# A change to a kernel

A Trainium2 kernel in Tile for eight cores. Each change is traced through the code before it is run; then its result is given, and at the end why.

## The inputs

From the reference program:

~~~python
D_MODEL = 1024
BATCH = 1
SEQ = 2048
DEPTH = 1
N_MIXERS = 4
EPS = 1e-6
CONV_WIDTH = 31
HGRN_EXPAND = 128
HGRN_HEADS = D_MODEL // HGRN_EXPAND
HGRN_CHUNK = 64
POOL_WINDOWS = (2, 4, 8, 16)
POOL_GROUPS = len(POOL_WINDOWS)
POOL_DIM = D_MODEL // POOL_GROUPS
SB_HEADS = 16
SB_HEAD_DIM = D_MODEL // SB_HEADS
SB_BLOCK = 128
MOE_GROUPS = 4
MOE_EXPERTS_PER_GROUP = 8
MOE_EXPERTS = MOE_GROUPS * MOE_EXPERTS_PER_GROUP
MOE_TOP_K = 2
MOE_HIDDEN = D_MODEL // 2
MOE_BLOCK = 128
kernel_name = "hybrid_interleaved_conv_hgrn2_pool_stickbreak_hmoe"
_drawn_inputs = setup_float32
def setup_float32(seed: int = 0) -> dict:
    key = jax.random.key(0)
    ks = iter(jax.random.split(key, 40))
    def nrm(shape, scale):
        return jax.random.normal(next(ks), shape, jnp.float32) * scale
    D = D_MODEL
    NA, NB, NC, ND = (_n_layers_of(m) for m in range(N_MIXERS))
    inv = D ** -0.5
    E, F = MOE_EXPERTS, MOE_HIDDEN
    return {
        "x": nrm((BATCH, SEQ, D), 1.0),
        "c": nrm((BATCH, D), 1.0),
        "ada_w": nrm((DEPTH, D, 6 * D), 0.5 * inv),
        "ada_b": nrm((DEPTH, 6 * D), 0.02),
        "norm_mix_g": 1.0 + nrm((DEPTH, D), 0.05),
        "norm_ffn_g": 1.0 + nrm((DEPTH, D), 0.05),
        "final_g": 1.0 + nrm((D,), 0.05),
        "conv_w_in": nrm((NA, D, 2 * D), inv),
        "conv_b_in": nrm((NA, 2 * D), 0.02),
        "conv_w_dw": nrm((NA, CONV_WIDTH, D), CONV_WIDTH ** -0.5),
        "conv_b_dw": nrm((NA, D), 0.02),
        "conv_ln_g": 1.0 + nrm((NA, D), 0.05),
        "conv_ln_b": nrm((NA, D), 0.02),
        "conv_w_out": nrm((NA, D, D), inv),
        "hgrn_w_in": nrm((NB, D, 4 * D), inv),
        "hgrn_lb_logits": nrm((DEPTH, D), 0.5),
        "hgrn_norm_g": 1.0 + nrm((NB, D), 0.05),
        "hgrn_w_out": nrm((NB, D, D), inv),
        "pool_w": nrm((NC, POOL_GROUPS, POOL_DIM, POOL_DIM), POOL_DIM ** -0.5),
        "pool_b": nrm((NC, D), 0.02),
        "pool_scale": 1.0 + nrm((NC, D), 0.1),
        "sb_w_qkv": nrm((ND, D, 3 * D), inv),
        "sb_w_out": nrm((ND, D, D), inv),
        "moe_w_rg": nrm((DEPTH, D, MOE_GROUPS), inv),
        "moe_b_rg": nrm((DEPTH, MOE_GROUPS), 0.01),
        "moe_w_re": nrm((DEPTH, D, E), inv),
        "moe_b_re": nrm((DEPTH, E), 0.01),
        "moe_w_gate": nrm((DEPTH, E, D, F), inv),
        "moe_w_up": nrm((DEPTH, E, D, F), inv),
        "moe_w_down": nrm((DEPTH, E, F, D), F ** -0.5),
    }
def setup_float32(seed=0):
    import zlib
    import numpy as np
    out = dict(_drawn_inputs(seed))
    spreads = {}
    factors = {'ada_b': 2.886,
     'norm_mix_g': 4.592,
     'norm_ffn_g': 3.051,
     'conv_b_in': 8.0,
     'conv_b_dw': 7.935,
     'conv_ln_g': 4.365,
     'conv_ln_b': 8.0,
     'moe_b_rg': 8.0,
     'moe_b_re': 8.0}
    for name, (base, spread) in spreads.items():
        noise = np.random.default_rng([zlib.crc32(name.encode()), seed]).standard_normal(out[name].shape)
        drawn = base * np.exp(spread * noise) if base else spread * noise
        out[name] = __import__('jax').numpy.asarray(drawn.astype(out[name].dtype))
    for name, factor in factors.items():
        out[name] = (out[name] * factor).astype(out[name].dtype)
    return out
def setup_inputs():
    return {k: jnp.asarray(v).astype(jnp.bfloat16) for k, v in setup_float32(0).items()}
~~~

## The kernel

This version passes the check below. Parts that the changes do not touch are left out, as marked.

~~~python
import numpy as np
from concourse import mybir
import concourse.bass as bass
from concourse.libnrt import PhysicalAddress, get_dma_mask_from_physical, logical_to_physical_core_id
BF = mybir.dt.bfloat16
F32 = mybir.dt.float32
F16 = mybir.dt.float16
I32 = mybir.dt.int32
U32 = mybir.dt.uint32
AX = ("core_a", "core_b", "hbm")
ALU = mybir.AluOpType
AF = mybir.ActivationFunctionType
GROUP = [list(range(8))]
EPS = 1e-6
NEG = -1e30
def input_shard_spec():
    return {"ada_w": (None, None, AX)}
def kernel(tc, ins, outs):
    nc = tc.nc
    out = outs[0]
    V, S, G, T = nc.vector, nc.scalar, nc.gpsimd, nc.tensor
    pid = nc.partition_id()
# ... lines 23 to 29 left out
    hbuf = nc.dram_tensor("hbuf", [2048, 1024], BF)
    ybuf = nc.dram_tensor("ybuf", [2048, 1024], BF)
    rbuf = nc.dram_tensor("rbuf", [2048, 1024], BF)
    ubuf = nc.dram_tensor("ubuf", [1024, 292], F16)
    keep = tc.sbuf_pool(name="keep", bufs=1)
    kp = keep.__enter__()
    def kt(shape, dt, name):
        return kp.tile(shape, dt, name=name)
# ... lines 38 to 56 left out
    V.memset(mhalf[:], -0.5)
    def rsqrt(ap):
        G.tensor_tensor(ap, ap, mhalf[:, 0:ap.shape[-1]], ALU.pow)
    W = []
# ... lines 61 to 70 left out
    VT = kt([128, 128], F32, "VT")
# ... lines 72 to 76 left out
    SL = [kt([128, 512], F16, f"sl{i}") for i in range(2)]
    ysb = [kt([128, 1024], BF, f"ysb{i}") for i in range(6)]
    zz = kt([128, 512], BF, "zz")
# ... lines 80 to 84 left out
    wob = r1p.tile([128, 8, 1024], BF, name="wob")
    wo = wob[:].bitcast(F16)
    yT = r1p.tile([128, 8, 256], F16, name="yT")
    r2 = tc.sbuf_pool(name="r2", bufs=1, side="right")
    r2p = r2.__enter__()
    win = r2p.tile([128, 8, 2048], BF, name="win")
    hT = r2p.tile([128, 8, 289], F16, name="hT")
    U = r2p.tile([128, 8, 292], F16, name="U")
    U4 = r2p.tile([128, 8, 4, 284], F16, name="U4")
    wdT = r2p.tile([128, 8, 32], BF, name="wdT")
    wS = r2p.tile([128, 4, 8, 8], BF, name="wS")
    i4 = r2p.tile([128, 32], BF, name="i4")
    g1h = r2p.tile([128, 1024], F16, name="g1h")
    D = r2p.tile([128, 8, 4, 8, 32], BF, name="D")
# ... lines 99 to 102 left out
    ada = cp.tile([128, 8, 768], BF, name="ada")
    vrow = cp.tile([128, 128], BF, name="vrow")
    xh = cp.tile([32, 1024], BF, name="xh")
    wdr = cp.tile([31, 1024], BF, name="wdr")
# ... lines 107 to 111 left out
    for n, cnt in vecs:
        off[n] = r0
        r0 += cnt
    def load_vec(n, q):
        ap = ins[n]
        src = ap[:] if len(ap.shape) == 1 else ap[0, :]
        cnt = dict(vecs)[n]
        q.dma_start(out=vrow[off[n]:off[n] + cnt, :], in_=src.rearrange("(k p) -> k p", p=128))
    crow = cp.tile([8, 128], BF, name="crow")
    hoff = ((pid + 7) % 8) * 256 + 224
    def load_ada(h):
        nc.sync.dma_start(out=ada[:, 4 * h:4 * h + 4, :],
                          in_=ins["ada_w"][0, 512 * h:512 * h + 512, :].rearrange("(k p) f -> p k f", p=128))
# ... lines 125 to 135 left out
    w_in = ins["conv_w_in"][0]
    def load_win(c):
        for half in range(2):
            c0 = half * 1024 + c * 256
            nc.sync.dma_start(out=win[:, :, c0:c0 + 256], in_=w_in[:, c0:c0 + 256].rearrange("(k p) f -> p k f", p=128))
    load_win(0)
    def load_w(g, n):
        src = ins[("moe_w_gate", "moe_w_up", "moe_w_down")[n]]
        nc.sync.dma_start(out=W[g][n][:], in_=src[0, bass.ds(pid + g * 8, 1), :, :].rearrange("a (k p) f -> p (a k) f", p=128))
    def rowcast(halves, items):
        for n, dst in items:
            for h in range(2):
                for kk in range(4):
                    k = 4 * h + kk
                    for x, src in enumerate((bhi, blo)):
                        T.matmul(halves[h][:, kk * 128:(kk + 1) * 128], src[:, n, k:k + 1].to_broadcast([128, 128]), id16[:],
                                 start=(x == 0), stop=(x == 1))
                S.activation(dst[:, h * 512:(h + 1) * 512], halves[h], AF.Copy)
    with tc.psum_pool(name="psA", bufs=1) as pp:
        pm = pp.tile([128, 2, 512], F32, name="pm")
        pcv = pp.tile([128, 256], BF, name="pcv")
        T.transpose(pcv[:, 128:136], crow[:], idb[0:8, 0:8])
        cT = cp.tile([128, 8], F32, name="cT")
        V.tensor_copy(cT[:], pcv[:, 128:136])
        sg = cp.tile([128, 8], F32, name="csg")
        S.activation(sg[:], cT[:], AF.Sigmoid)
        cs = cp.tile([128, 8], F32, name="cs")
        V.tensor_tensor(cs[:], cT[:], sg[:], ALU.mult)
        chl = cp.tile([128, 8, 2], F16, name="chl")
# ... lines 165 to 171 left out
        mymod = cp.tile([128, 6], F32, name="mymod")
        V.tensor_reduce(mymod[:], pm[:, :, 0:12].rearrange("p h (t n) -> p t h n", n=2), mybir.AxisListType.XY, ALU.add)
        amod = cp.tile([128, 8, 6], F32, name="amod")
# ... lines 175 to 179 left out
        nc.sync.dma_start(out=wr[:, :, 4:36], in_=ins["moe_w_re"][0].rearrange("(k p) f -> p k f", p=128))
        nc.sync.dma_start(out=br[:, 0:4], in_=ins["moe_b_rg"][:, :])
        nc.sync.dma_start(out=br[:, 4:36], in_=ins["moe_b_re"][:, :])
        pw = pp.tile([128, 8, 32], BF, name="pwd")
        for k in range(8):
# ... lines 185 to 187 left out
        ss = cp.tile([128, 3], F32, name="ss")
        V.memset(ss[:], 1.0)
        jk = cp.tile([128, 1024], BF, name="jkp")
# ... lines 191 to 193 left out
        rs = cp.tile([128, 3], F32, name="rs")
        V.tensor_scalar(rs[:], ss[:], 1.0 / 1024, EPS, ALU.mult, ALU.add)
        rsqrt(rs[:])
        xs = cp.tile([128, 3, 1024], F16, name="xs")
        V.tensor_scalar(xs[:, 0, :], xo[:, 0, :], rs[:, 0:1], None, ALU.mult)
        S.activation(xs[:, 1, :], xo[:, 1, :], AF.Copy, scale=rs[:, 1:2])
        V.tensor_scalar(xs[0:32, 2, :], xh[:], rs[0:32, 2:3], None, ALU.mult)
        for t_ in [zz] + SL + ysb:
            tc.keep_in_program_order(V.memset(t_[:], 0.0))
        px = [pp.tile([128, 2, 512], F16, name=f"px{kk}") for kk in range(4)]
        for k in range(8):
# ... lines 205 to 210 left out
        for n in range(8):
            T.matmul(pm[:, 0, :], id16[:], xs[:, n % 2, 0:512], start=True, stop=True)
        with tc.collective(replica_groups=GROUP, shared_outs=[amod[:]], sems=1) as cc:
            cc.remote_dma_broadcast_einops(amod[:], mymod[:], remote_sem=cc.sems[0], repeat="R p f -> S p R f")
            cc.wait_inc(cc.sems[0], 16, acquire=[amod[:]])
        V.tensor_tensor(modT[:], amod[:].rearrange("p r f -> p (r f)"), VT[:, off["ada_b"]:off["ada_b"] + 48], ALU.add)
        sh1, sc1, g1, sh2, sc2, g2 = [modT[:, 8 * s:8 * s + 8] for s in range(6)]
        A1 = cp.tile([128, 8], F32, name="A1")
# ... lines 219 to 226 left out
        fgc = VT[:, off["final_g"]:off["final_g"] + 8]
        for n, src in enumerate((g1, A2[:], sh2, g2, fgc)):
            V.tensor_copy(bcol[:, n, :], src)
        V.tensor_copy(bhi[:], bcol[:])
        V.tensor_tensor(blo[:], bcol[:], bhi[:], ALU.subtract)
# ... lines 232 to 239 left out
        for k in range(8):
            (V if k in (0, 1, 3) else G).tensor_tensor(
                D[:, k], i4[:, None, None, :].to_broadcast([128, 4, 8, 32]), wS[:, :, k, :, None].to_broadcast([128, 4, 8, 32]), ALU.mult)
    r3.__exit__(None, None, None)
    r4 = tc.sbuf_pool(name="r4", bufs=1, side="right")
    r4p = r4.__enter__()
    y16 = r4p.tile([128, 8, 256], F16, name="y16")
    ysq = r4p.tile([128, 8, 256], BF, name="ysq")
    rl = r4p.tile([128, 2, 2, 128], F16, name="rl")
    st = r4p.tile([128, 4, 2], F32, name="st")
    z16 = r4p.tile([128, 128], F16, name="z16")
    V.memset(z16[:], 0.0)
    wk = r4p
    bin_ = VT[:, off["conv_b_in"]:off["conv_b_in"] + 16]
    psC = tc.psum_pool(name="psC", bufs=1)
    ppc = psC.__enter__()
    Y = [ppc.tile([128, 2, 256], F32, name=f"Y{i}") for i in range(4)]
    wk2p = tc.sbuf_pool(name="wk2", bufs=2, side="right")
    wk2 = wk2p.__enter__()
    units = [Y[u % 4][:, u // 4, :] for u in range(8)]
    bdw, lng, lnb = [VT[:, off[n]:off[n] + 8] for n in ("conv_b_dw", "conv_ln_g", "conv_ln_b")]
    def conv(u):
        for m_ in range(8):
            for i in range(4):
                T.matmul(units[u][32 * i:32 * i + 32, :], D[:, u, i, m_, :], U4[:, u, i, 4 * m_:4 * m_ + 256],
                         start=(m_ == 0), stop=(m_ == 7), tile_position=(0, 32 * i))
        V.tensor_scalar(y16[:, u, :], units[u], bdw[:, u:u + 1], None, ALU.add)
        S.activation(ysq[:, u, :], units[u], AF.Square, bias=bdw[:, u:u + 1])
    with tc.psum_pool(name="psB", bufs=2) as pp:
        for ct in range(8):
            pa = pp.tile([128, 289], F32, name="pa")
            pg = pp.tile([128, 289], F32, name="pg")
            for ps, c0 in ((pg, 1024), (pa, 0)):
                for k in range(8):
                    T.matmul(ps[:], win[:, k, c0 + ct * 128:c0 + (ct + 1) * 128], hT[:, k, :], start=(k == 0), stop=(k == 7))
            bb = wk2.tile([128, 2], F32, name="bb")
            V.tensor_tensor(bb[:, 1:2], pg[:, 288:289], bin_[:, 8 + ct:9 + ct], ALU.add)
            sgt = wk2.tile([128, 288], F32, name="sgt")
            S.activation(sgt[:], pg[:, 0:288], AF.Sigmoid, bias=bb[:, 1:2])
            V.tensor_tensor(bb[:, 0:1], pa[:, 288:289], bin_[:, ct:ct + 1], ALU.add)
            V.scalar_tensor_tensor(U[:, ct, 0:288], pa[:, 0:288], bb[:, 0:1], sgt[:], ALU.add, ALU.mult)
            V.tensor_scalar(U[:, ct, 0:32], U[:, ct, 0:32], pidt[:, 1:2], None, ALU.mult)
            nc.sync.dma_start(out=ubuf[ct * 128:ct * 128 + 128, :], in_=U[:, ct, :])
            if ct in (1, 3, 5, 6, 7):
                c0 = ct - 1 if ct < 6 else ct
                for s_ in range(4):
                    q = G if ct < 6 else (nc.sync, nc.scalar)[s_ % 2]
                    q.dma_start(out=U4[32 * s_:32 * s_ + 32, c0:ct + 1, :, :].rearrange("c k i x -> c (k i) x"),
                                      in_=ubuf[c0 * 128:ct * 128 + 128, s_ + 2:s_ + 286].rearrange("(k c) x -> c k x", c=32))
            if ct == 1:
                rowcast([Y[n][:].rearrange("p a b -> p (a b)") for n in (2, 3)], ((0, g1h),))
            if 2 <= ct < 6:
                for k in (2 * ct - 4, 2 * ct - 3):
                    tc.keep_in_program_order(V.tensor_tensor(wo[:, k, :], wob[:, k, :], g1h[:], ALU.mult))
            if ct >= 3:
                conv(ct - 3)
    V.tensor_copy(W[0][0][0:1, 0, 0:8], U4[0:1, 7, 0, 0:8])
    for g in range(2):
        for n in range(3):
            load_w(g, n)
    with tc.psum_pool(name="psD", bufs=1) as pp:
        pst = pp.tile([128, 4], F32, name="pst")
        plt = pp.tile([128, 2, 2, 128], F32, name="pln")
        RC = [pp.tile([128, 512], F32, name=f"rc{i}") for i in range(2)]
        T.matmul(pst[:], z16[:], ones16[:, 0:4], start=True, stop=False)
        def stats(u):
            for t in range(2):
                for x, (src, one) in enumerate(((y16, ones16), (ysq, onesb))):
                    T.matmul(pst[:, 2 * x + t:2 * x + t + 1], src[:, u, t * 128:(t + 1) * 128], one[:, 0:1], start=False,
                             stop=(u == 7 and x == 1 and t == 1))
        for u in range(4):
            stats(u)
        conv(5)
        stats(4)
        rowcast([r_[:] for r_ in RC], ((1, A2b), (2, B2b)))
        tc.keep_in_program_order(V.tensor_copy(wr32[:], wr[:]))
        tc.keep_in_program_order(V.tensor_copy(br32[:], br[:]))
        tc.keep_in_program_order(V.tensor_tensor(wrA[:], wr32[:], A2[:, :, None].to_broadcast([128, 8, 36]), ALU.mult))
        T.matmul(RC[0][:, 0:36], ones32[0:1, :], br32[:], start=True, stop=False)
        for k in range(8):
            T.matmul(RC[0][:, 0:36], bcol[:, 2, k:k + 1].to_broadcast([128, 128]), wr32[:, k, :], start=False, stop=(k == 7))
        tc.keep_in_program_order(V.tensor_copy(browb[:], RC[0][:, 0:36]))
        for u in range(6, 8):
            conv(u)
# ... lines 324 to 330 left out
        V.tensor_tensor(st[:, 2, :], st[:, 1, :], st[:, 2, :], ALU.subtract)
        V.tensor_scalar(st[:, 2, :], st[:, 2, :], 0.0, EPS, ALU.max, ALU.add)
        rsqrt(st[:, 2, :])
        V.scalar_tensor_tensor(st[:, 3, :], st[:, 0, :], -1.0, st[:, 2, :], ALU.mult, ALU.mult)
        for t in range(2):
            dl = wk2.tile([128, 2, 128], F32, name="dl")
# ... lines 337 to 342 left out
        for t in range(2):
            c = slice(128 * t, 128 * t + 128)
            zc = wk2.tile([128, 8, 128], F16, name="zc")
            tc.keep_in_program_order(V.tensor_tensor(zc[:], y16[:, :, c], rl[:, t, 0:1, :].to_broadcast([128, 8, 128]), ALU.mult))
            tc.keep_in_program_order(V.tensor_tensor(zc[:], zc[:], rl[:, t, 1:2, :].to_broadcast([128, 8, 128]), ALU.add))
            for u in range(8):
                S.activation(yT[:, u, c], zc[:, u, :], AF.Silu, scale=lng[:, u:u + 1], bias=lnb[:, u:u + 1])
# ... lines 350 to 352 left out
    r2.__exit__(None, None, None)
    late = tc.sbuf_pool(name="late", bufs=1, side="right")
    lp = late.__enter__()
    x2 = lp.tile([128, 2, 1024], F32, name="x2")
    hi = lp.tile([128, 2, 1024], BF, name="hi")
    for g in range(2, 4):
        W[g] = [lp.tile([128, 8, 512], BF, name=f"wg{g}"), lp.tile([128, 8, 512], BF, name=f"wu{g}"), lp.tile([128, 4, 1024], BF, name=f"wd{g}")]
    for n in range(3):
        load_w(2, n)
    wpool = tc.sbuf_pool(name="work", bufs=2, side="right")
    wk = wpool.__enter__()
    aroute = kt([128, 8, 2, 4], F32, "aroute")
    route = kt([128, 2, 4], F32, "route")
    wgt = kt([128, 2, 2], F32, "wgt")
    iota4 = kt([128, 8], F32, "iota4")
    G.iota(iota4[:], [[1, 8]], base=0, channel_multiplier=0, allow_small_or_imprecise_dtypes=True)
    junk2 = wk.tile([128, 1024], BF, name="junk2")
    gp = wk.tile([128, 2, 8], F32, name="gp")
    V.memset(gp[:], NEG)
    V.memset(route[:], 0.0)
    with tc.psum_pool(name="psE", bufs=1) as pp, \
            tc.collective(replica_groups=GROUP, shared_outs=[hbuf[:, :], aroute[:]], sems=2) as cc:
        po = [[pp.tile([128, 512], F32, name=f"po{i}{n}") for n in range(2)] for i in range(2)]
        s2s = [wk.tile([128, 1], F32, name="s2") for _ in range(2)]
        def normed(i):
            h2 = wk.tile([128, 1024], F32, name="h2")
            for n in range(2):
                c = slice(n * 512, (n + 1) * 512)
                tc.keep_in_program_order(V.scalar_tensor_tensor(h2[:, c], po[i][n][:], s2s[i][:], A2b[:, c], ALU.mult, ALU.mult))
                tc.keep_in_program_order(V.tensor_tensor(hi[:, i, c], h2[:, c], B2b[:, c], ALU.add))
            cc.remote_dma_broadcast_einops(hbuf[:, :].rearrange("(R i p) f -> i p R f", R=8, p=128)[i], hi[:, i, :],
                                           remote_sem=cc.sems[0], repeat="R p f -> S p R f")
        for i in range(2):
# ... lines 386 to 390 left out
        hlT = [wk.tile([128, 8, 128], F32, name="hlT") for _ in range(2)]
        plt = pp.tile([128, 2, 36], F32, name="pl")
        pl = [plt[:, i, :] for i in range(2)]
        for i in range(2):
            sq = wk.tile([128, 2], F32, name="sq")
# ... lines 396 to 403 left out
            for n in range(2):
                pt = pp.tile([128, 4, 128], F32, name=f"pt{(2 * i + n) % 3}")
# ... lines 406 to 415 left out
        L = wk.tile([128, 2, 36], F32, name="L")
# ... lines 417 to 419 left out
        gm = wk.tile([128, 2, 8], F32, name="gm")
        gi = wk.tile([128, 2, 8], U32, name="gi")
# ... lines 422 to 426 left out
        oh = wk.tile([128, 2, 4], F32, name="oh")
        V.tensor_tensor(oh[:], iota4[:, None, 0:4].to_broadcast([128, 2, 4]), route[:, :, 0:1].to_broadcast([128, 2, 4]), ALU.is_equal)
        ing4 = wk.tile([128, 2, 4, 8], F32, name="ing4")
        V.tensor_tensor(ing4[:], L[:, :, 4:36].rearrange("p i (g e) -> p i g e", g=4), oh[:, :, :, None].to_broadcast([128, 2, 4, 8]), ALU.mult)
        ing = wk.tile([128, 2, 8], F32, name="ing")
        V.tensor_reduce(ing[:], ing4[:].rearrange("p i g e -> p i e g"), mybir.AxisListType.X, ALU.add)
        v8 = wk.tile([128, 2, 8], F32, name="v8")
        i8 = wk.tile([128, 2, 8], U32, name="i8")
# ... lines 435 to 442 left out
        dd = wk.tile([128, 2, 6], F32, name="dd")
        tc.keep_in_program_order(V.tensor_tensor(dd[:, :, 0:4], gp[:, :, 0:4], gm[:, :, 0:1].to_broadcast([128, 2, 4]), ALU.subtract))
        V.tensor_tensor(dd[:, :, 4], v8[:, :, 0], v8[:, :, 1], ALU.subtract)
        V.tensor_tensor(dd[:, :, 5], v8[:, :, 1], v8[:, :, 0], ALU.subtract)
        sp = wk.tile([128, 2, 6], F32, name="sp")
        sn = wk.tile([128, 2, 4], F32, name="sn")
# ... lines 449 to 453 left out
        se = wk.tile([128, 2, 1], F32, name="se")
        V.tensor_reduce(se[:], sn[:], mybir.AxisListType.X, ALU.add)
        V.reciprocal(se[:], se[:])
        for i in range(2):
            V.tensor_scalar(wgt[:, i, :], sp[:, i, 4:6], se[:, i, :], 0.5, ALU.mult, ALU.mult)
        cc.wait_inc(cc.sems[1], 16, acquire=[aroute[:]])
        cc.wait_inc(cc.sems[0], 32, acquire=[hbuf[:, :]])
    wpool.__exit__(None, None, None)
    r1.__exit__(None, None, None)
    mpool = tc.sbuf_pool(name="moe", bufs=1)
    mp = mpool.__enter__()
    xg = mp.tile([128, 12, 1024], BF, name="xg")
    xsT = [mp.tile([128, 8, 512], BF, name=f"xsT{i}") for i in range(2)]
    hid = [mp.tile([128, 4, 512], BF, name=f"hid{i}") for i in range(2)]
    g2b, fgb = lp.tile([128, 1024], F32, name="g2b"), A2b
    psG = tc.psum_pool(name="psG", bufs=1)
    psg = psG.__enter__()
    PG = [psg.tile([128, 512], F32, name=f"pgt{i}") for i in range(2)]
    PU = [psg.tile([128, 512], F32, name=f"put{i}") for i in range(2)]
    PD = [psg.tile([128, 512], F32, name=f"pdt{i}") for i in range(2)]
    S.activation(hid[0][0:1, 0, 0:8], zz[0:1, 0:8], AF.Silu)
    io128 = kt([128, 128], F32, "io128")
    G.iota(io128[:], [[1, 128]], base=0, channel_multiplier=0, allow_small_or_imprecise_dtypes=True)
# ... lines 477 to 483 left out
    G.iota(cofs[:], [[0, 4], [128, 4]], base=0, channel_multiplier=0, allow_small_or_imprecise_dtypes=True)
    rt = aroute[:].rearrange("p r i f -> p (r i) f")
    m = kt([128, 17, 4], F16, "m")
    V.memset(m[:], 0.0)
    pos = kt([128, 16, 4], F32, "pos")
    tot = kt([1, 4], F32, "tot")
    cnt = kt([1, 4, 4], I32, "cnt")
    flag = kt([1, 2], I32, "flag")
    qofs = kt([128, 16], F32, "qofs")
    G.iota(qofs[:], [[128, 8], [0, 2]], base=1, channel_multiplier=0, allow_small_or_imprecise_dtypes=True)
    q1 = kt([128, 16], F32, "q1")
    mf = kt([128, 16, 4], F16, "mf")
    ri = kt([128, 2, 2], I32, "ri")
    gidx = kt([128, 16], I32, "gidx")
    sidx = kt([128, 16], I32, "sidx")
    ipool = tc.sbuf_pool(name="idx", bufs=1)
    ip = ipool.__enter__()
    it = {}
    def itile(shape, dt, name):
        if name not in it:
            it[name] = ip.tile(shape, dt, name=name)
        return it[name]
    def positions(ps):
        mine = itile([128, 16], F16, "mine")
        m2 = itile([128, 16], F16, "m2")
        V.tensor_scalar(mine[:], rt[:, :, 1], pidt[:, 0:1], None, ALU.is_equal)
        V.tensor_scalar(m2[:], rt[:, :, 2], pidt[:, 0:1], None, ALU.is_equal)
        V.tensor_tensor(mine[:], mine[:], m2[:], ALU.add)
        V.tensor_tensor(mf[:], iota4[:, None, 0:4].to_broadcast([128, 16, 4]), rt[:, :, 0:1].to_broadcast([128, 16, 4]), ALU.is_equal)
        V.tensor_tensor(m[:, 0:16, :], mf[:], mine[:, :, None].to_broadcast([128, 16, 4]), ALU.mult)
        pc = ps[:, 0:68].rearrange("p (j g) -> p j g", g=4)
        T.matmul(pc, tri16[:], m[:], start=True, stop=False)
        for j in range(16):
            T.matmul(pc[:, j + 1:17, :], ones16[:], m[:, j:j + 1, :].to_broadcast([128, 16 - j, 4]), start=False, stop=(j == 15))
        V.tensor_copy(pos[:], pc[:, 0:16, :])
        S.activation(tot[:], pc[0:1, 16, :], AF.Copy)
        pq = ps[:, 68:84]
        T.matmul(pq, tri16[:], mine[:], start=True, stop=False)
        T.matmul(pq[:, 1:16:2], ones16[:], mine[:, 0:16:2], start=False, stop=True)
    def sendrows(ps):
        pq = ps[:, 68:84]
        qs = itile([128, 16], F32, "qs")
        V.tensor_tensor(q1[:], pq, qofs[:], ALU.add)
        V.tensor_scalar(qs[:], pq, 128.0, 896.0, ALU.is_ge, ALU.mult)
        V.tensor_tensor(q1[:], q1[:], qs[:], ALU.add)
    def returns(ps):
        eq = itile([128, 2, 2, 8], F32, "eq")
        V.tensor_tensor(eq[:], iota4[:, None, None, :].to_broadcast([128, 2, 2, 8]), route[:, :, 1:3, None].to_broadcast([128, 2, 2, 8]),
                        ALU.is_equal)
        ind = itile([128, 2, 8], F16, "ind")
        V.tensor_tensor(ind[:], eq[:, :, 0, :], eq[:, :, 1, :], ALU.add)
        pr = ps[:, 84:100].rearrange("p (i c) -> p i c", i=2)
        T.matmul(pr, tri16[:], ind[:], start=True, stop=False)
        T.matmul(pr[:, 1, :], ones16[:], ind[:, 0, :], start=False, stop=True)
        V.tensor_tensor(eq[:], eq[:], pr[:, :, None, :].to_broadcast([128, 2, 2, 8]), ALU.mult)
        rp = itile([128, 2, 2], F32, "rp")
        V.tensor_reduce(rp[:], eq[:], mybir.AxisListType.X, ALU.add)
        rq = itile([128, 2, 2], F32, "rq")
        V.tensor_scalar(rq[:], rp[:], 128.0, 896.0, ALU.is_ge, ALU.mult)
        V.scalar_tensor_tensor(rp[:], route[:, :, 1:3], 128.0, rp[:], ALU.mult, ALU.add)
        V.tensor_tensor(rq[:], rq[:], rp[:], ALU.add)
        V.tensor_copy(ri[:], rq[:])
        i8 = itile([128, 16, 8], F16, "i8")
        i9 = itile([128, 16, 8], F16, "i9")
        for t_, f in ((i8, 1), (i9, 2)):
            V.tensor_tensor(t_[:], iota4[:, None, :].to_broadcast([128, 16, 8]), rt[:, :, f:f + 1].to_broadcast([128, 16, 8]), ALU.is_equal)
        V.tensor_tensor(i8[:], i8[:], i9[:], ALU.add)
        pe = itile([128, 16, 4, 8], F16, "pe")
        V.tensor_tensor(pe[:], mf[:, :, :, None].to_broadcast([128, 16, 4, 8]), i8[:, :, None, :].to_broadcast([128, 16, 4, 8]), ALU.mult)
        pn = ps[0:1, 100:356]
        for i in range(2):
            T.matmul(pn.rearrange("p (d x) -> p d x", d=8), ones16[:, 0:1],
                     pe[:].rearrange("p (d i) g c -> p d i (g c)", i=2)[:, :, i, :], start=(i == 0), stop=(i == 1))
        ce = itile([1, 32], F32, "ce")
        cp = itile([1, 64], F32, "cp")
        V.tensor_reduce(ce[:], pn.rearrange("p (d x) -> p x d", d=8), mybir.AxisListType.X, ALU.add)
        V.tensor_reduce(cp[:].rearrange("p (d c) -> p d c", d=8), pn.rearrange("p (d g c) -> p d c g", d=8, g=4), mybir.AxisListType.X, ALU.add)
        fl = itile([1, 2], F32, "fl")
        V.tensor_reduce(fl[:, 0:1], ce[:], mybir.AxisListType.X, ALU.max)
        V.tensor_reduce(fl[:, 1:2], cp[:], mybir.AxisListType.X, ALU.max)
        V.tensor_scalar(fl[:, 0:1], fl[:, 0:1], 512.0, None, ALU.is_gt)
        V.scalar_tensor_tensor(fl[:, 1:2], fl[:, 1:2], 128.0, fl[:, 0:1], ALU.is_gt, ALU.max)
        V.tensor_copy(flag[:], fl[:])
    def build(r, pp):
        mm = itile([128, 16, 4], F32, "mm")
        V.scalar_tensor_tensor(mm[:], pos[:], 512.0 * (r + 1), m[:, 0:16, :], ALU.is_lt, ALU.mult)
        if r:
            V.scalar_tensor_tensor(mm[:], pos[:], 512.0 * r, mm[:], ALU.is_ge, ALU.mult)
        tt = itile([128, 16, 4], F32, "tt")
        V.scalar_tensor_tensor(tt[:], pos[:], -512.0 * r, gofs[:], ALU.add, ALU.add)
        V.tensor_tensor(tt[:], tt[:], mm[:], ALU.mult)
        slot = itile([128, 16], F32, "slot")
        V.tensor_reduce(slot[:], tt[:], mybir.AxisListType.X, ALU.add)
        sloti = itile([128, 16], I32, "sloti")
        V.tensor_scalar(sloti[:], slot[:], -1.0, None, ALU.add)
        hi7 = itile([128, 16], I32, "hi7")
        V.tensor_scalar(hi7[:], sloti[:], 7, None, ALU.logical_shift_right)
        lo7 = itile([128, 16], I32, "lo7")
        V.tensor_scalar(lo7[:], sloti[:], 127, None, ALU.bitwise_and)
        lo7f = itile([128, 16], F32, "lo7f")
        V.tensor_copy(lo7f[:], lo7[:])
        oB = itile([128, 16, 16], F16, "oB")
        V.tensor_tensor(oB[:], io128[:, None, 0:16].to_broadcast([128, 16, 16]), hi7[:, :, None].to_broadcast([128, 16, 16]), ALU.is_equal)
        oBt = itile([128, 16, 2, 16], F16, "oBt")
        for x, v_ in enumerate((tok1, q1)):
            V.tensor_tensor(oBt[:, :, x, :], oB[:], v_[:, :, None].to_broadcast([128, 16, 16]), ALU.mult)
        oA = itile([128, 16, 128], F16, "oA")
        for j in range(16):
            (G if j > 12 else V).tensor_scalar(oA[:, j, :], io16[:], lo7f[:, j:j + 1], None, ALU.is_equal)
        pi = pp.tile([128, 2, 16], F32, name="pi")
        for j in range(16):
            T.matmul(pi[:], oA[:, j, :], oBt[:, j], start=(j == 0), stop=(j == 15))
        V.tensor_scalar(gidx[:], pi[:, 0, :], -1.0, 0.0, ALU.add, ALU.max)
        V.tensor_scalar(sidx[:], pi[:, 1, :], -1.0, None, ALU.add)
        cf = itile([1, 4, 4], F32, "cf")
        tr_ = itile([1, 4], F32, "totr")
        V.tensor_scalar(tr_[:], tot[:], -512.0 * r, None, ALU.add)
        V.tensor_tensor(cf[:], tr_[:, :, None].to_broadcast([1, 4, 4]), cofs[:], ALU.is_gt)
        V.tensor_scalar(cf[:], cf[:], 127.0, 1.0, ALU.mult, ALU.add)
        V.tensor_scalar(cf[:, :, 0], tr_[:], 1.0, 512.0, ALU.max, ALU.min)
        V.tensor_copy(cnt[:], cf[:])
    ENG = ((T, mybir.EngineType.PE), (S, mybir.EngineType.Activation), (V, mybir.EngineType.DVE))
    def chunk(c, src):
        G.indirect_dma_start(xg[:, c % 12, :], None, src[:, :], bass.IndirectOffsetOnAxis(ap=gidx[:, c:c + 1], axis=0))
    def widths(engs):
        for eng, et in engs:
            for g in range(4):
                _, ns = nc.values_load_multi_w_load_instructions(cnt[0:1, g, :], engines=(et,), min_val=1, max_val=512)
                reg = eng.shape_register
                eng.move_shape([reg(4 * g + c) for c in range(4)], [[(1, ns[0])]] + [[(1, n), (128, 4)] for n in ns[1:]])
                if eng is T:
                    eng.move_shape([reg(16 + 3 * g + c) for c in range(3)], [[(1, n)] for n in ns[1:]])
                elif eng is S:
                    eng.move_shape([reg(16 + 2 * g + x) for x in range(2)], [[(1, ns[2]), (w, 8)] for w in (128, 512)])
                else:
                    eng.move_shape([reg(16 + 4 * g + x) for x in range(4)],
                                   [[(1, n), (w, 8)] for n in (ns[1], ns[3]) for w in (128, 512)])
    def experts(pt, key, src):
        sh = lambda ap, eng, i: ap.shape_from_register(eng.shape_register(i))
        ycount = [0]
        def trans(g):
            for c in range(4):
                p_ = pt[c % 2]
                f = (lambda ap: sh(ap, T, 15 + 3 * g + c)) if c else (lambda ap: ap)
                for k in range(8):
                    T.matmul(f(p_[:, k, :]), xg[:, (4 * g + c) % 12, k * 128:(k + 1) * 128], f(idb[:]), start=True, stop=True, is_transpose=True)
                dst = xsT[g % 2][:, :, c * 128:(c + 1) * 128]
                if c % 2:
                    V.tensor_copy(sh(dst, V, 17 + 4 * g + c - 1), sh(p_[:], V, 16 + 4 * g + c - 1))
                elif c:
                    S.activation(sh(dst, S, 17 + 2 * g), sh(p_[:], S, 16 + 2 * g), AF.Copy)
                else:
                    S.activation(dst, p_[:], AF.Copy)
        def gate_up(g):
            for mt in range(4):
                pg, pu, sl = PG[mt % 2], PU[mt % 2], SL[mt % 2]
                for ps, w in ((pg, W[g][0]), (pu, W[g][1])):
                    for k in range(8):
                        T.matmul(sh(ps[:], T, 4 * g), w[:, k, mt * 128:(mt + 1) * 128], sh(xsT[g % 2][:, k, :], T, 4 * g),
                                 start=(k == 0), stop=(k == 7))
                S.activation(sh(sl[:], S, 4 * g), sh(pg[:], S, 4 * g), AF.Silu)
                V.tensor_tensor(hid[g % 2][:, mt, :], pu[:], sl[:], ALU.mult)
        def down(g):
            for c in (3, 2, 1, 0):
                f = (lambda ap, eng: sh(ap, eng, 4 * g + c)) if c else (lambda ap, eng: ap)
                y = ysb[ycount[0] % 6]
                pd = (PD, (PG[0], PU[0]))[c % 2]
                ycount[0] += 1
                for h in range(2):
                    for mt in range(4):
                        T.matmul(f(pd[h][:], T), hid[g % 2][:, mt, c * 128:(c + 1) * 128], f(W[g][2][:, mt, h * 512:(h + 1) * 512], T),
                                 start=(mt == 0), stop=(mt == 3))
                    if h:
                        S.activation(f(y[:, 512:1024], S), f(pd[h][:], S), AF.Copy)
                    else:
                        V.tensor_copy(f(y[:, 0:512], V), f(pd[h][:], V))
                sc = G.indirect_dma_start(hbuf[:, :], bass.IndirectOffsetOnAxis(ap=sidx[:, 4 * g + c:4 * g + c + 1], axis=0), y[:], None,
                                          bounds_check=2047, oob_is_err=False)
                tc.declare_no_dep(sc.ins, group=key, reason="distinct rows")
                tc.add_to_no_dep_group(key, sc.ins)
        trans(0)
        for c in range(12, 16):
            chunk(c, src)
        gate_up(0)
        for g in range(4):
            if g < 3:
                trans(g + 1)
            down(g)
            if g < 3:
                gate_up(g + 1)
    with tc.psum_pool(name="psF", bufs=1) as pp:
        ps = pp.tile([128, 512], F32, name="ps")
        positions(ps)
        sendrows(ps)
        build(0, pp)
        for c in range(12):
            chunk(c, hbuf)
        returns(ps)
        for t_ in PG + PU:
            tc.keep_in_program_order(T.matmul(t_[:], zz[:, 0:128], zz[:], start=True, stop=True))
        for n, dst in ((3, g2b), (4, fgb)):
            for h in range(2):
                for kk in range(4):
                    for x, src in enumerate((bhi, blo)):
                        tc.keep_in_program_order(T.matmul(
                            PD[h][:, kk * 128:(kk + 1) * 128], src[:, n, 4 * h + kk:4 * h + kk + 1].to_broadcast([128, 128]), id16[:],
                            start=(x == 0), stop=(x == 1)))
                S.activation(dst[:, h * 512:(h + 1) * 512], PD[h][:], AF.Copy)
        G.tensor_copy(W[3][0][0:1, 0, 0:8], xg[0:1, 11, 0:8])
        for n in range(3):
            load_w(3, n)
        widths(ENG)
    with tc.psum_pool(name="psH", bufs=1) as pp:
        experts([pp.tile([128, 8, 128], BF, name=f"ptx{i}") for i in range(2)], "sc0", hbuf)
    def back(h):
        r_ = slice(1024 * h, 1024 * h + 1024)
        with tc.collective(replica_groups=GROUP, shared_outs=[rbuf[r_, :]], sems=1) as cc:
            cc.remote_dma_broadcast_einops(rbuf[r_, :].rearrange("(R t) f -> R t f", R=8), hbuf[r_, :], remote_sem=cc.sems[0],
                                           rearrange="R (S t) f -> S R t f")
            cc.wait_inc(cc.sems[0], 16, acquire=[rbuf[r_, :]])
    more = nc.values_load(flag[0:1, 1:2], min_val=0, max_val=1)
    with tc.If(more > 0):
        over = nc.values_load(flag[0:1, 0:1], min_val=0, max_val=1)
        with tc.If(over > 0):
            with tc.collective(replica_groups=GROUP, shared_outs=[ybuf[:, :]], sems=1) as cc:
                for i in range(2):
                    cc.remote_dma_broadcast_einops(ybuf[:, :].rearrange("(R i p) f -> i p R f", R=8, p=128)[i], hi[:, i, :],
                                                   remote_sem=cc.sems[0], repeat="R p f -> S p R f")
                cc.wait_inc(cc.sems[0], 32, acquire=[ybuf[:, :]])
            for r in range(1, 4):
                with tc.psum_pool(name=f"psF{r}", bufs=1) as pp:
                    build(r, pp)
                    for c in range(12):
                        chunk(c, ybuf)
                    widths(ENG)
                with tc.psum_pool(name=f"psH{r}", bufs=1) as pp:
                    experts([pp.tile([128, 8, 128], BF, name=f"ptx{r}{i}") for i in range(2)], f"sc{r}", ybuf)
        back(1)
    ipool.__exit__(None, None, None)
    psG.__exit__(None, None, None)
    mpool.__exit__(None, None, None)
    back(0)
    with tc.sbuf_pool(name="fin", bufs=1, side="right") as fp:
        dw = fp.tile([128, 2, 2, 128], F16, name="dw")
        for i in range(2):
            for n in range(2):
                V.tensor_scalar(dw[:, i, n, :], id16[:], wgt[:, i, n:n + 1], None, ALU.mult)
        orecv = fp.tile([128, 8, 2, 1024], BF, name="orecv")
        yy = [[fp.tile([128, 1024], BF, name=f"y{i}{n}") for n in range(2)] for i in range(2)]
        for i in range(2):
            for n in range(2):
                G.indirect_dma_start(yy[i][n][:], None, rbuf[:, :], bass.IndirectOffsetOnAxis(ap=ri[:, i, n:n + 1], axis=0))
        oo = [fp.tile([128, 1024], BF, name=f"oo{i}") for i in range(2)]
        with tc.psum_pool(name="psZ", bufs=1) as pp, \
                tc.collective(replica_groups=GROUP, shared_outs=[orecv[:]], sems=2) as cc:
            for i in range(2):
                acc = fp.tile([128, 1024], F32, name=f"acc{i}")
                pf = pp.tile([128, 1024], F32, name=f"pf{i}")
                for h in range(2):
                    c = slice(512 * h, 512 * h + 512)
                    for n in range(2):
                        T.matmul(pf[:, c], dw[:, i, n, :], yy[i][n][:, c], start=(n == 0), stop=(n == 1))
                    V.tensor_tensor(acc[:, c], pf[:, c], g2b[:, c], ALU.mult)
                    V.tensor_tensor(acc[:, c], acc[:, c], x2[:, i, c], ALU.add)
                jk = fp.tile([128, 1024], BF, name="jk")
                s3 = fp.tile([128, 1], F32, name=f"s3{i}")
# ... lines 750 to 753 left out
                for arm in tc.SwitchCoreId([mybir.EngineType.Pool], n=128):
# ... lines 755 to 759 left out
                    if rank:
                        cc.remote_dma(orecv[:, rank, i, :], oo[i][:], remote_sem=cc.sems[i], pid=pas[0].pnc,
                                      routing_id=pas[0].rid, dma_engine_mask=masks[rank])
                    else:
                        if not i:
                            cc.wait_entry_barrier(synchronizes=[orecv[:]])
                        G.tensor_copy(orecv[:, 0, i, :], oo[i][:])
                        cc.wait_inc(cc.sems[i], sum(bin(k).count("1") for k in masks[1:]), acquire=[orecv[:, :, i, :]])
            with tc.If(pid == 0):
                for i in range(2):
                    nc.sync.dma_start(out=out[0].rearrange("(R i p) f -> i p R f", R=8, p=128)[i], in_=orecv[:, :, i, :])
    late.__exit__(None, None, None)
    keep.__exit__(None, None, None)
~~~

## The check

Each version is built for the chip and then run in the instruction-level simulator with its race detector on. The run must end, and the outputs must be finite and agree with the reference within bounds. A version can fail by a data race, a semaphore race, a deadlock, NaN or inf, wrong values, a read of memory that it has not written, or a refusal by the build. The simulator fills memory that was never written with NaN and refuses most reads of bytes that still belong to an earlier tile. Tile gives a tile its slot at its first write; tiles of one tag take their slots in the order in which the code first writes them, while other ready work may be reordered; a deadlock over slots is found when the kernel is built.

## Change 1, to the kernel above

~~~diff
--- before.py
+++ after.py
@@ -528,8 +528,8 @@
         V.tensor_tensor(q1[:], q1[:], qs[:], ALU.add)
     def returns(ps):
         eq = itile([128, 2, 2, 8], F32, "eq")
-        V.tensor_tensor(eq[:], iota4[:, None, None, :].to_broadcast([128, 2, 2, 8]), route[:, :, 1:3, None].to_broadcast([128, 2, 2, 8]),
-                        ALU.is_equal)
+        tc.keep_in_program_order(V.tensor_tensor(
+            eq[:], iota4[:, None, None, :].to_broadcast([128, 2, 2, 8]), route[:, :, 1:3, None].to_broadcast([128, 2, 2, 8]), ALU.is_equal))
         ind = itile([128, 2, 8], F16, "ind")
         V.tensor_tensor(ind[:], eq[:, :, 0, :], eq[:, :, 1, :], ALU.add)
         pr = ps[:, 84:100].rearrange("p (i c) -> p i c", i=2)
@@ -546,7 +546,8 @@
         i8 = itile([128, 16, 8], F16, "i8")
         i9 = itile([128, 16, 8], F16, "i9")
         for t_, f in ((i8, 1), (i9, 2)):
-            V.tensor_tensor(t_[:], iota4[:, None, :].to_broadcast([128, 16, 8]), rt[:, :, f:f + 1].to_broadcast([128, 16, 8]), ALU.is_equal)
+            tc.keep_in_program_order(V.tensor_tensor(
+                t_[:], iota4[:, None, :].to_broadcast([128, 16, 8]), rt[:, :, f:f + 1].to_broadcast([128, 16, 8]), ALU.is_equal))
         V.tensor_tensor(i8[:], i8[:], i9[:], ALU.add)
         pe = itile([128, 16, 4, 8], F16, "pe")
         V.tensor_tensor(pe[:], mf[:, :, :, None].to_broadcast([128, 16, 4, 8]), i8[:, :, None, :].to_broadcast([128, 16, 4, 8]), ALU.mult)
@@ -562,7 +563,7 @@
         V.tensor_reduce(fl[:, 0:1], ce[:], mybir.AxisListType.X, ALU.max)
         V.tensor_reduce(fl[:, 1:2], cp[:], mybir.AxisListType.X, ALU.max)
         V.tensor_scalar(fl[:, 0:1], fl[:, 0:1], 512.0, None, ALU.is_gt)
-        V.scalar_tensor_tensor(fl[:, 1:2], fl[:, 1:2], 128.0, fl[:, 0:1], ALU.is_gt, ALU.max)
+        V.tensor_scalar(fl[:, 1:2], fl[:, 1:2], 128.0, None, ALU.is_gt)
         V.tensor_copy(flag[:], fl[:])
     def build(r, pp):
         mm = itile([128, 16, 4], F32, "mm")
@@ -603,8 +604,8 @@
         V.tensor_scalar(cf[:, :, 0], tr_[:], 1.0, 512.0, ALU.max, ALU.min)
         V.tensor_copy(cnt[:], cf[:])
     ENG = ((T, mybir.EngineType.PE), (S, mybir.EngineType.Activation), (V, mybir.EngineType.DVE))
-    def chunk(c, src):
-        G.indirect_dma_start(xg[:, c % 12, :], None, src[:, :], bass.IndirectOffsetOnAxis(ap=gidx[:, c:c + 1], axis=0))
+    def chunk(c):
+        G.indirect_dma_start(xg[:, c % 12, :], None, hbuf[:, :], bass.IndirectOffsetOnAxis(ap=gidx[:, c:c + 1], axis=0))
     def widths(engs):
         for eng, et in engs:
             for g in range(4):
@@ -618,7 +619,7 @@
                 else:
                     eng.move_shape([reg(16 + 4 * g + x) for x in range(4)],
                                    [[(1, n), (w, 8)] for n in (ns[1], ns[3]) for w in (128, 512)])
-    def experts(pt, key, src):
+    def experts(pt, key):
         sh = lambda ap, eng, i: ap.shape_from_register(eng.shape_register(i))
         ycount = [0]
         def trans(g):
@@ -657,13 +658,13 @@
                         S.activation(f(y[:, 512:1024], S), f(pd[h][:], S), AF.Copy)
                     else:
                         V.tensor_copy(f(y[:, 0:512], V), f(pd[h][:], V))
-                sc = G.indirect_dma_start(hbuf[:, :], bass.IndirectOffsetOnAxis(ap=sidx[:, 4 * g + c:4 * g + c + 1], axis=0), y[:], None,
+                sc = G.indirect_dma_start(ybuf[:, :], bass.IndirectOffsetOnAxis(ap=sidx[:, 4 * g + c:4 * g + c + 1], axis=0), y[:], None,
                                           bounds_check=2047, oob_is_err=False)
                 tc.declare_no_dep(sc.ins, group=key, reason="distinct rows")
                 tc.add_to_no_dep_group(key, sc.ins)
         trans(0)
         for c in range(12, 16):
-            chunk(c, src)
+            chunk(c)
         gate_up(0)
         for g in range(4):
             if g < 3:
@@ -677,7 +678,7 @@
         sendrows(ps)
         build(0, pp)
         for c in range(12):
-            chunk(c, hbuf)
+            chunk(c)
         returns(ps)
         for t_ in PG + PU:
             tc.keep_in_program_order(T.matmul(t_[:], zz[:, 0:128], zz[:], start=True, stop=True))
@@ -694,35 +695,31 @@
             load_w(3, n)
         widths(ENG)
     with tc.psum_pool(name="psH", bufs=1) as pp:
-        experts([pp.tile([128, 8, 128], BF, name=f"ptx{i}") for i in range(2)], "sc0", hbuf)
-    def back(h):
-        r_ = slice(1024 * h, 1024 * h + 1024)
-        with tc.collective(replica_groups=GROUP, shared_outs=[rbuf[r_, :]], sems=1) as cc:
-            cc.remote_dma_broadcast_einops(rbuf[r_, :].rearrange("(R t) f -> R t f", R=8), hbuf[r_, :], remote_sem=cc.sems[0],
-                                           rearrange="R (S t) f -> S R t f")
-            cc.wait_inc(cc.sems[0], 16, acquire=[rbuf[r_, :]])
-    more = nc.values_load(flag[0:1, 1:2], min_val=0, max_val=1)
-    with tc.If(more > 0):
-        over = nc.values_load(flag[0:1, 0:1], min_val=0, max_val=1)
-        with tc.If(over > 0):
-            with tc.collective(replica_groups=GROUP, shared_outs=[ybuf[:, :]], sems=1) as cc:
-                for i in range(2):
-                    cc.remote_dma_broadcast_einops(ybuf[:, :].rearrange("(R i p) f -> i p R f", R=8, p=128)[i], hi[:, i, :],
-                                                   remote_sem=cc.sems[0], repeat="R p f -> S p R f")
-                cc.wait_inc(cc.sems[0], 32, acquire=[ybuf[:, :]])
-            for r in range(1, 4):
-                with tc.psum_pool(name=f"psF{r}", bufs=1) as pp:
-                    build(r, pp)
-                    for c in range(12):
-                        chunk(c, ybuf)
-                    widths(ENG)
-                with tc.psum_pool(name=f"psH{r}", bufs=1) as pp:
-                    experts([pp.tile([128, 8, 128], BF, name=f"ptx{r}{i}") for i in range(2)], f"sc{r}", ybuf)
-        back(1)
+        experts([pp.tile([128, 8, 128], BF, name=f"ptx{i}") for i in range(2)], "sc0")
+    over = nc.values_load(flag[0:1, 0:1], min_val=0, max_val=1)
+    with tc.If(over > 0):
+        for r in range(1, 4):
+            with tc.psum_pool(name=f"psF{r}", bufs=1) as pp:
+                build(r, pp)
+                for c in range(12):
+                    chunk(c)
+                widths(ENG)
+            with tc.psum_pool(name=f"psH{r}", bufs=1) as pp:
+                experts([pp.tile([128, 8, 128], BF, name=f"ptx{r}{i}") for i in range(2)], f"sc{r}")
     ipool.__exit__(None, None, None)
     psG.__exit__(None, None, None)
     mpool.__exit__(None, None, None)
-    back(0)
+    with tc.collective(replica_groups=GROUP, shared_outs=[rbuf[:, :]], sems=2) as cc:
+        def back(h):
+            r_ = slice(1024 * h, 1024 * h + 1024)
+            cc.remote_dma_broadcast_einops(rbuf[r_, :].rearrange("(R t) f -> R t f", R=8), ybuf[r_, :], remote_sem=cc.sems[h],
+                                           rearrange="R (S t) f -> S R t f")
+        back(0)
+        more = nc.values_load(flag[0:1, 1:2], min_val=0, max_val=1)
+        with tc.If(more > 0):
+            back(1)
+            cc.wait_inc(cc.sems[1], 16, acquire=[rbuf[1024:2048, :]])
+        cc.wait_inc(cc.sems[0], 16, acquire=[rbuf[0:1024, :]])
     with tc.sbuf_pool(name="fin", bufs=1, side="right") as fp:
         dw = fp.tile([128, 2, 2, 128], F16, name="dw")
         for i in range(2):
~~~

### Trace

1. Hunks in order.
 - `returns`: `eq`, `i8`, `i9` writes on Vector gain `tc.keep_in_program_order`. Same tiles and shapes.
 - `fl[:, 1:2]`: the max with `fl[:, 0:1]` is dropped; only `> 128.0` remains.
 - `chunk` and `experts` lose `src`; gathers always read `hbuf`.
 - The scatter in `down` targets `ybuf` instead of `hbuf`.
 - Call sites follow the new signatures.
 - The tail: `over` is no longer nested in `more`; the second broadcast of `hi` into `ybuf` is removed, with its wait of 32; `back` reads `ybuf`, and both calls sit in one collective with `sems=2`, after the three pools close.

2. Vector hints. `eq` reads `iota4` and `route`; `i8` and `i9` read `iota4` and `rt`. All were written before `returns` was called: `G.iota(iota4[:]...)`, the route code, and `cc.wait_inc(cc.sems[1], 16, acquire=[aroute[:]])`. Could the kept order form a cycle? `eq` comes first and needs nothing from `i8`; the kept zero matmuls into `PG + PU` come later in the code and read only `zz`. Every kept instruction depends only on earlier code, so program order itself satisfies the set.

3. Flags. Operands of `V.tensor_scalar(fl[:, 1:2], fl[:, 1:2], 128.0, None, ALU.is_gt)` are F32 in SBUF with an immediate, the same form as the line above it for column 0. Take `ce` max 600 and `cp` max 90: flags become (1, 0). `over` runs rounds 1 to 3, and `more` is 0. Is the second half then needed? A (source, destination) pair with 90 rows gets positions up to 90, so `qs` adds 0 and every row stays below 1024. Only a pair above 128 gets the 896 added, and exactly then flag 1 is set. The dropped max was needed only for the old nesting.

4. Could cores disagree about `more`, leaving one waiting on sems[1] for a sender that skipped `back(1)`? `pn` is computed from `mf`, `i8` and `i9`, which come from all 2048 tokens in `rt`, and counts every destination `d` and core `c`; it does not use `pidt`. Every core holds the same `aroute`, so the flags agree on all eight cores.

5. Gathers. Round 0 reads `hbuf` after `cc.wait_inc(cc.sems[0], 32, acquire=[hbuf[:, :]])`: two broadcasts of 16 increments each. Rounds 1 to 3 now read `hbuf` as well. Does anything overwrite it? The only scatter writes `ybuf`, so the rows of `h` remain there. The removed rebroadcast and its wait existed because the old scatter destroyed them; no reader of that copy is left.

6. Scatter conflicts. Group g, chunk c use `sidx[:, 4*g+c]`; rows are distinct per key, and the declared group exempts only the scatters of one key. `back` reads `ybuf`, which is not in a group, so Tile must order it behind all the scatters. The old read of `hbuf` by `back` had the same dependence. No unordered pair arises here.

7. Semaphores at the tail. sems[0] gets one einops broadcast, `back(0)`, met by a wait of 16. sems[1] gets `back(1)` inside the If, met by 16 inside the same If. The two halves now use different semaphores, so increments cannot mix. The wait on sems[0] precedes the gathers from `rbuf` through `acquire=[rbuf[0:1024, :]]`. Trip with `more == 0`: send half 0, skip, wait 16. Trip with `more == 1`: send half 0, send half 1, wait both. Each core sends before waiting, so no cycle shows. How the builder treats an If with a send and its wait within a collective is not decided by the printed lines.

8. Who writes the bytes `back(0)` reads? It sends `ybuf[r_, :]` with `r_` = 0 to 1024, whole. Formerly the source was `hbuf[r_, :]`, all 2048 rows of which the broadcast `hbuf[:, :].rearrange("(R i p) f -> i p R f", ...)` had filled: 8 × 2 × 128 rows. Unscattered rows still held `h`. The new source has no such fill: the one printed full write of `ybuf` was the broadcast inside the old `over` branch, which the diff deletes.

9. Which rows of `ybuf` does the scatter cover? `sidx` is `q1 - 1` for slots in use, and -1 for empty slots, since an all-zero column of the one-hot matmul gives 0. With `bounds_check=2047, oob_is_err=False`, -1 writes no row. For source core 0, `qofs` is 1 and `pq` is a token's place within the 256 tokens of that core, so the pair's rows start at row 0 of its block; core 7's start at 896. Each block in the first half has 128 rows.

10. How full is a block? Each of 256 tokens takes two different experts in its chosen group, and the expert's index within the group is the core. That is 512 picks over 8 cores, 64 per block on average. For all 64 blocks to reach 128 rows would need 8192 picks in all, while only 8 × 512 = 4096 exist. So at least half of the rows of the first halves, 4096 of 8192 over the eight cores, are never scattered, whatever the routing. `over` cannot help: later rounds only place rows from those same picks.

11. Could the unwritten rows be harmless? The final gathers use `ri`, which names only scattered rows, so `yy`, `acc` and the output could stay finite if the copy were tolerated. But `remote_dma_broadcast_einops` itself reads the unscattered rows of `ybuf`, and the check lists a read of memory the version has not written as a failure. The zeroing of `SL` and `ysb` shows initialisation of partly written sources; for `ysb`, an empty chunk has only -1 indices, yet its 128 rows are still cleared before a DMA reads them. Nothing printed does that for `ybuf`. Left-out lines could fill it, though the passing code had no printed use for such a fill.

12. Space: no tile is added; `ybuf` and `rbuf` exist already at [2048, 1024]. The pools close before the collective, and `flag` is in `keep`, so the later `values_load` of `flag[0:1, 1:2]` reads a live tile.

13. Weighing. Flags, hints, semaphores and gathers close. The standing fault is the read by `back(0)` of `ybuf` rows without a writer, certain by the count in step 10. It is expected first at that DMA, before any output value is formed. The remaining doubt is whether an unseen line clears `ybuf`. The forecast is a refused read of unwritten memory.

Verdict before the run: it reads memory that it has not written, or goes out of bounds (chance of passing: 27 in 100).

### Result

The version produced NaN or inf.

~~~text
concourse.bass_interp.WorkerFailure: Worker process crashed during simulation: 4 (exit code 1), 7 (exit code 1)
Worker 4 raised bass_rust.NonfiniteError: ybuf has 92160 nan elements, 70.3125%
(The other workers' errors are in this exception's `raised`, and on stderr.)
~~~

## Trying a fix

Steps 8 to 11 found this fault. Worker 4's 92160 nan elements of `ybuf`, 70.3125%, are 90 of the 128 rows in one [128, 1024] block sent by `back(0)`; 38 rows were scattered. `ybuf` needs a full fill before the scatters, second half included for `back(1)`.

~~~diff
--- before.py
+++ after.py
@@ -371,4 +371,6 @@
     V.memset(gp[:], NEG)
     V.memset(route[:], 0.0)
+    for j in range(16):
+        nc.sync.dma_start(out=ybuf[128 * j:128 * j + 128, :], in_=ysb[0][:])
     with tc.psum_pool(name="psE", bufs=1) as pp, \
             tc.collective(replica_groups=GROUP, shared_outs=[hbuf[:, :], aroute[:]], sems=2) as cc:
~~~

`ysb[0]` is zeroed over [128, 1024] and first rewritten in `down`, so 16 copies fill all 2048 rows. No space is added. Tile should order each scatter behind the fill, since the fill is outside the exempt group, and both `back` calls then read written rows. The risks are how the group treats the earlier plain write, and a fault at the If inside the collective that the NaN hid. Both seem less likely than a pass. Chance of passing: 80 in 100.

The patched version passed the check.

The patched version passed, so with all 2048 rows of `ybuf` filled no read meets NaN; it was not run on a chip. The fill only quiets the check, because the added rows are never gathered. It costs 16 copies that the scatters, and the first rewrite of `ysb[0]`, must wait for. That the block was "sent by `back(0)`" is likely, not shown: the message names only `ybuf`.

## Why change 1 failed

By the check's text never-written memory holds NaN, and a push reads its whole source, whichever rows the receiver uses later. Before the change `back` pushed `hbuf`, which the broadcasts in `normed` had filled, so a row that the scatter skipped still held `h`.

On a chip only the checker objects: whatever bytes lay in the unscattered rows would travel to `rbuf` and be read by nothing.

The trace in hindsight. The forecast named the right fault, though the result reports it as NaN or inf and not as a read of unwritten memory. Step 8 found the missing writer, and step 10 made it certain.

Step 7 is false in "Trip with `more == 0`: send half 0, skip, wait 16", and likewise in "wait both" and "Each core sends before waiting": `cc.wait_inc` executes nothing by default, inside the If too; it holds this core's later accesses to the rows in `acquire=`. The increments, 8 senders × 2 = 16, are right.

Settled by the first run: no left-out line fills all the rows that are sent, the doubt in steps 11 and 13. The If inside a collective, left open in step 7, stands unchanged in the patched version, which the builder accepted. Step 9 rested on `tri16`, whose definition is left out.

To carry over. When a change redirects a sparse scatter to another DRAM buffer that is later sent whole, count the rows the scatter can cover and look for the line that writes the rest of the new buffer.
